# A change to a kernel

A Trainium2 kernel in raw Bass. Each change is traced through the code before it is run; then its result is given, and at the end why.

## The inputs

From the reference program:

~~~python
D_MODEL = 1024
BATCH = 1
SEQ = 512
DEPTH = 2
N_MIXERS = 3
N_HEADS = 8
HEAD_DIM = 128
WIDTH = N_HEADS * HEAD_DIM
ROPE_THETA = 10000.0
NORM_EPS = 1e-6
Q_BLOCK = 128
MOBA_BLOCK = 256
MOBA_TOPK = 3
MOBA_Q_CHUNK = 8
DIFF_SUB_DIM = HEAD_DIM // 2
DIFF_LAMBDA_STD = 0.1
kernel_name = "hybrid_moba_fox_diffattn_gated"
_drawn_inputs = setup_inputs
def setup_inputs(seed: int = 0) -> dict:
    key = jax.random.key(seed)
    ks = jax.random.split(key, 20)
    na, nbl, nc = _layers_of(0), _layers_of(1), _layers_of(2)
    f32 = jnp.float32
    w_in_scale = D_MODEL ** -0.5
    w_out_scale = WIDTH ** -0.5
    def gain(k, shape):
        return 1.0 + 0.02 * jax.random.normal(k, shape, f32)
    return {
        "x": jax.random.normal(ks[0], (BATCH, SEQ, D_MODEL), f32),
        "norm_g": gain(ks[1], (DEPTH, D_MODEL)),
        "w_out": jax.random.normal(ks[2], (DEPTH, WIDTH, D_MODEL), f32) * w_out_scale,
        "a_w_in": jax.random.normal(ks[3], (na, D_MODEL, 4 * WIDTH), f32) * w_in_scale,
        "a_q_norm": gain(ks[4], (na, HEAD_DIM)),
        "a_k_norm": gain(ks[5], (na, HEAD_DIM)),
        "b_w_in": jax.random.normal(ks[6], (nbl, D_MODEL, 4 * WIDTH + N_HEADS), f32) * w_in_scale,
        "b_f_bias": jax.random.uniform(ks[7], (nbl, N_HEADS), f32, minval=1.0, maxval=4.0),
        "b_q_norm": gain(ks[8], (nbl, HEAD_DIM)),
        "b_k_norm": gain(ks[9], (nbl, HEAD_DIM)),
        "c_w_in": jax.random.normal(ks[10], (nc, D_MODEL, 4 * WIDTH), f32) * w_in_scale,
        "c_q_norm": gain(ks[11], (nc, DIFF_SUB_DIM)),
        "c_k_norm": gain(ks[12], (nc, DIFF_SUB_DIM)),
        "c_lambda_q1": DIFF_LAMBDA_STD * jax.random.normal(ks[13], (nc, DIFF_SUB_DIM), f32),
        "c_lambda_k1": DIFF_LAMBDA_STD * jax.random.normal(ks[14], (nc, DIFF_SUB_DIM), f32),
        "c_lambda_q2": DIFF_LAMBDA_STD * jax.random.normal(ks[15], (nc, DIFF_SUB_DIM), f32),
        "c_lambda_k2": DIFF_LAMBDA_STD * jax.random.normal(ks[16], (nc, DIFF_SUB_DIM), f32),
        "c_subln": gain(ks[17], (nc, HEAD_DIM)),
    }
def setup_inputs(seed=0):
    import zlib
    import numpy as np
    out = dict(_drawn_inputs(seed))
    spreads = {}
    factors = {'norm_g': 5.593, 'a_q_norm': 8.0, 'a_k_norm': 8.0, 'b_q_norm': 8.0, 'b_k_norm': 8.0}
    for name, (base, spread) in spreads.items():
        noise = np.random.default_rng([zlib.crc32(name.encode()), seed]).standard_normal(out[name].shape)
        drawn = base * np.exp(spread * noise) if base else spread * noise
        out[name] = __import__('jax').numpy.asarray(drawn.astype(out[name].dtype))
    for name, factor in factors.items():
        out[name] = (out[name] * factor).astype(out[name].dtype)
    return out
~~~

## The kernel

This version passes the check below. Parts that the changes do not touch are left out, as marked.

~~~python
from contextlib import ExitStack
import concourse.bass as bass
import concourse.mybir as mybir
P = 128
SEQ = 512
DM = 1024
HEADS = 8
LAYERS = 2
TILES = SEQ // P
KC = DM // P
CH = SEQ // TILES * 4
OUT_CHUNKS = DM // CH
JOBS = HEADS + OUT_CHUNKS
RAW = 4
EPS = 1e-6
SCALE = float(P) ** -0.5
MASKED = -3.0e38
TRI = sum(P * (t + 1) for t in range(TILES))
F32 = mybir.dt.float32
F32R = mybir.dt.float32r
BF16 = mybir.dt.bfloat16
ALU = mybir.AluOpType
ACT = mybir.ActivationFunctionType
AX = mybir.AxisListType
S_AT = {3: (3, 0), 2: (4, 0), 1: (5, 0), 0: (5, 256)}
T_ORDER = (3, 2, 1, 0)
PT_AT = {0: (3, 0), 1: (4, 0), 2: (5, 0), 3: (5, 256)}
P_COL = {t: sum(P * (u + 1) for u in range(t)) for t in range(TILES)}
PT_COL = {j: sum(SEQ - P * i for i in range(j)) for j in range(TILES)}
PT_GROUPS = ((0,), (1,), (2, 3))
def build_trunk(nc, x, norm_g, w_out, a_w_in, a_q_norm, a_k_norm, b_w_in, b_f_bias, b_q_norm,
                b_k_norm, rope_cos, rope_sin, out):
    with ExitStack() as ctx:
        def sb(name, shape, dt=F32):
            return ctx.enter_context(nc.sbuf_tensor(name, shape, dt))
        def sem(name):
            return ctx.enter_context(nc.semaphore(name))
        xs = sb("xs", [P, TILES, DM])
        hT_hi = sb("hT_hi", [P, KC, SEQ], F32R)
        hT_lo = sb("hT_lo", [P, KC, SEQ], F32R)
        w_raw = sb("w_raw", [P, RAW, CH])
        w_hi = sb("w_hi", [P, 2, KC, CH], F32R)
        w_lo = sb("w_lo", [P, 2, KC, CH], F32R)
        yT_hi = sb("yT_hi", [P, HEADS, SEQ], F32R)
        yT_lo = sb("yT_lo", [P, HEADS, SEQ], F32R)
        qkn = sb("qkn", [P, TILES, 2, P])
# ... lines 47 to 51 left out
        probs = sb("probs", [P, TRI])
# ... lines 53 to 80 left out
        banks = ctx.enter_context(nc.psum_tensor("banks", [P, 8, SEQ], F32))
        Z_BANK, QT_BANK, Y_BANK = 2, 6, 7
        LOGF_BANK, CUM_BANK = 3, 4
# ... lines 84 to 87 left out
        qk_gain_in = sem("qk_gain_in")
        raw_in = [sem(f"raw_in{n}") for n in range(RAW)]
        out_saved = sem("out_saved")
        const_steps = sem("const_steps")
        consts_set = sem("consts_set")
        tables_set = sem("tables_set")
        tri_set = sem("tri_set")
        whi_set = sem("whi_set")
        wlo_set = sem("wlo_set")
        xsq_set = sem("xsq_set")
        xms_set = sem("xms_set")
        xrs_set = sem("xrs_set")
        xn_set = sem("xn_set")
        hT_turned = sem("hT_turned")
        hThi_set = sem("hThi_set")
        hTlo_set = sem("hTlo_set")
# ... lines 104 to 108 left out
        rstd_set = sem("rstd_set")
        rot_set = sem("rot_set")
        qkn_set = sem("qkn_set")
# ... lines 112 to 140 left out
        block = ctx.enter_context(nc.Block())
        def wait(eng, s, n):
            if not isinstance(n, int) or n > 0:
                eng.wait_ge(s, n)
        def f32(ap):
            return ap.bitcast(F32)
        def bcast(ap, n):
            return ap.unsqueeze(1).broadcast_to([ap.shape[0], n, ap.shape[1]])
        def heads_loop(eng, layer, first, period, last):
            first(layer)
            period(layer, 0, 0)
            with eng.Fori(0, HEADS // 2 - 1) as i:
                for s in range(2):
                    period(layer, 2 * i + 1 + s, 1 - s)
            last(layer)
        @block.sync
        def _(sp):
            w_in = (a_w_in, b_w_in)
            def load_job(layer, h, src_of):
                j = JOBS * layer + h
                for k in range(KC):
                    wait(sp, wlo_set, KC * j + k - RAW + 1)
                    dst = w_raw[:, k % RAW, :]
                    src = src_of(k)
                    if len(src.shape) == 3:
                        dst = dst.rearrange("p (g n) -> p g n", n=P)
                    sp.dma_start(dst, src).then_inc(raw_in[k % RAW], 16)
            def head_src(layer, h):
                def src(k):
                    rows = w_in[layer][0, k * P:(k + 1) * P, 0:4 * DM].rearrange("p (g n) -> p g n", g=4)
                    return rows[:, :, bass.ds(h * P, P)]
                return src
            def out_src(layer, c):
                return lambda k: w_out[layer, k * P:(k + 1) * P, c * CH:(c + 1) * CH]
            for t in range(TILES):
                sp.dma_start(xs[:, t, :], x[0, t * P:(t + 1) * P, :]).then_inc(x_in[t], 16)
            load_job(0, 0, head_src(0, 0))
            for layer in range(LAYERS):
                with sp.Fori(1 - layer, HEADS) as h:
                    load_job(layer, h, head_src(layer, h))
                for c in range(OUT_CHUNKS):
                    load_job(layer, HEADS + c, out_src(layer, c))
                if layer + 1 < LAYERS:
                    sp.wait_ge(ylo_set, HEADS * (layer + 1))
                    sp.dma_start(gz[:, :, :].rearrange("p a n -> p (a n)"),
                                 norm_g[layer + 1].partition_broadcast(P)).then_inc(gain_in[layer + 1], 16)
                    sp.dma_start(cos_t[:, 0, 0, :], b_q_norm[0].partition_broadcast(P)).then_inc(qk_gain_in, 16)
                    sp.dma_start(cos_t[:, 0, 1, :], b_k_norm[0].partition_broadcast(P)).then_inc(qk_gain_in, 16)
            for t in range(TILES):
                sp.wait_ge(x_added, TILES * OUT_CHUNKS * (LAYERS - 1) + TILES * (OUT_CHUNKS - 1) + t + 1)
                sp.dma_start(out[0, t * P:(t + 1) * P, :], xs[:, t, :]).then_inc(out_saved, 16)
            sp.wait_ge(out_saved, 16 * TILES)
        @block.tensor
        def _(pe):
            def three(dst, pairs, first, last):
                n = len(pairs)
                for m, ((ah, al), (bh, bl)) in enumerate(pairs):
                    pe.matmul(dst, ah, bh, start=first and m == 0, stop=False)
                    pe.matmul(dst, ah, bl, start=False, stop=False)
                    mm = pe.matmul(dst, al, bh, start=False, stop=last and m == n - 1)
                return mm
            def turn_hidden(layer, t):
                n = TILES * layer + t
                buf = qkn[:, :, :, :].rearrange("p a b n -> p (a b n)") if t % 2 == 0 else probs[:, 0:DM]
                pe.wait_ge(xn_set, n + 1)
                for half in range(2):
                    wait(pe, hTlo_set, 2 * (n - 1) + half + 1)
                    for k in range(4):
                        c = half * 4 + k
                        mm = pe.transpose(banks[:, QT_BANK + half, k * P:(k + 1) * P],
                                          buf[:, c * P:(c + 1) * P], ident[:, :])
                    mm.then_inc(hT_turned, 1)
            def qkv(layer, h, slot, t):
                a = TILES * (HEADS * layer + h) + t
                if t == 0:
                    wait(pe, wlo_set, KC * (JOBS * layer + h + 1))
                if isinstance(h, int) and h == 0:
                    pe.wait_ge(hTlo_set, 2 * (TILES * layer + t + 1))
                wait(pe, vlo_set, a - 1)
                wait(pe, qkn_set, a - 1)
                mm = three(banks[:, t % 2, 0:3 * P],
                           [((hT_hi[:, k, t * P:(t + 1) * P], hT_lo[:, k, t * P:(t + 1) * P]),
                             (w_hi[:, slot, k, 0:3 * P], w_lo[:, slot, k, 0:3 * P])) for k in range(KC)],
                           True, True)
                mm.then_inc(a_done, 1)
            def zproj(layer, h, slot):
                g = HEADS * layer + h
                wait(pe, gate_set, g)
                mm = three(banks[:, Z_BANK, :],
                           [((w_hi[:, slot, k, 3 * P:], w_lo[:, slot, k, 3 * P:]),
                             (hT_hi[:, k, :], hT_lo[:, k, :])) for k in range(KC)], True, True)
                mm.then_inc(z_done, 1)
            def turn_qk(layer, h):
                g = HEADS * layer + h
                pe.wait_ge(qkn_set, TILES * (g + 1))
                wait(pe, qkTlo_set, 2 * g)
                wait(pe, y_gated, g)
                for m in range(2):
                    for t in range(TILES):
                        mm = pe.transpose(banks[:, QT_BANK + m, t * P:(t + 1) * P], qkn[:, t, m, :], ident[:, :])
                    mm.then_inc(qk_turned, 1)
            def scores(layer, h, s):
                g = HEADS * layer + h
                pe.wait_ge(qkTlo_set, 2 * (g + 1))
                wait(pe, pTlo_set, 3 * g)
                if layer == 1:
                    pe.wait_ge(c_set, 1)
                    pe.wait_ge(pick_set, h + 1)
                for t in T_ORDER:
# ... lines 250 to 262 left out
                    if t != 1:
                        mm.then_inc(s_done, 1)
            def turn_probs(layer, h):
                g = HEADS * layer + h
                pe.wait_ge(probs_set, TILES * (g + 1))
                for js in PT_GROUPS:
                    for j in js:
                        bank, col = PT_AT[j]
                        for t in range(j, TILES):
                            mm = pe.transpose(banks[:, bank, col + (t - j) * P:col + (t - j + 1) * P],
                                              probs[:, P_COL[t] + j * P:P_COL[t] + (j + 1) * P], ident[:, :])
                    mm.then_inc(p_turned, 1)
            def values(layer, h, s):
                g = HEADS * layer + h
                pe.wait_ge(pTlo_set, 3 * (g + 1))
                pe.wait_ge(vlo_set, TILES * (g + 1))
                wait(pe, qkTlo_set, 2 * (g + 1))
                parts = ((v_hi, pT_hi), (v_hi, pT_lo), (v_lo, pT_hi))
                work = [(0, *parts[0]), *((j, *ab) for j in range(1, TILES) for ab in parts),
                        (0, *parts[1]), (0, *parts[2])]
                for n, (j, a, b) in enumerate(work):
                    w = SEQ - j * P
                    mm = pe.matmul(banks[:, Y_BANK, j * P:SEQ], a[:, s, j, :], b[:, PT_COL[j]:PT_COL[j] + w],
                                   start=n == 0, stop=n == len(work) - 1)
                mm.then_inc(y_done, 1)
            def project(layer, c, t, ks, first, last):
                mm = three(banks[:, t, :],
                           [((yT_hi[:, k, t * P:(t + 1) * P], yT_lo[:, k, t * P:(t + 1) * P]),
                             (w_hi[:, c, k, :], w_lo[:, c, k, :])) for k in ks], first, last)
                if last:
                    mm.then_inc(o_done, 1)
            def logf():
                pe.wait_ge(wf_split, 2)
                for t in range(TILES):
                    mm = three(banks[:, LOGF_BANK, t * HEADS:(t + 1) * HEADS],
                               [((hT_hi[:, k, t * P:(t + 1) * P], hT_lo[:, k, t * P:(t + 1) * P]),
                                 (wf_hi[:, k, :], wf_lo[:, k, :])) for k in range(KC)], True, True)
                mm.then_inc(f_done, 1)
            def cumulate():
                pe.wait_ge(f_step, 4)
                pe.wait_ge(tri_set, 2)
                for t in range(TILES):
                    mm = pe.matmul(banks[0:HEADS, CUM_BANK, t * P:SEQ], flog[:, 3, t, :],
                                   sin_t[:, :, :, :].rearrange("p a b n -> p (a b n)")[:, 0:SEQ - t * P],
                                   start=t == 0, stop=t == TILES - 1)
                mm.then_inc(cum_done, 1)
            def first(layer):
                if layer == 0:
                    pe.wait_ge(consts_set, 1)
                    for t in range(TILES):
                        turn_hidden(layer, t)
                    qkv(layer, 0, 0, 0)
                else:
                    qkv(layer, 0, 0, 0)
                    turn_hidden(layer, TILES - 1)
                for t in range(1, TILES):
                    qkv(layer, 0, 0, t)
                if layer == 1:
                    logf()
                zproj(layer, 0, 0)
                if layer == 1:
                    cumulate()
                turn_qk(layer, 0)
            def period(layer, h, s):
                qkv(layer, h + 1, 1 - s, 0)
                scores(layer, h, s)
                qkv(layer, h + 1, 1 - s, 1)
                qkv(layer, h + 1, 1 - s, 2)
                turn_probs(layer, h)
                qkv(layer, h + 1, 1 - s, 3)
                values(layer, h, s)
                zproj(layer, h + 1, 1 - s)
                turn_qk(layer, h + 1)
            def last(layer):
# ... lines 337 to 340 left out
                scores(layer, h, 1)
                pe.wait_ge(wlo_set, KC * (JOBS * layer + HEADS + 1))
                pe.wait_ge(ylo_set, g - 1)
                pe.wait_ge(vlo_set, TILES * g)
# ... lines 345 to 352 left out
                for t in range(TILES):
                    project(layer, 0, t, [h], False, True)
                pe.wait_ge(wlo_set, KC * (JOBS * layer + HEADS + 2))
                for t in range(TILES):
                    pe.wait_ge(x_added, u + 1 + t)
# ... lines 358 to 363 left out
        def _(act):
# ... lines 365 to 369 left out
            act.dma_start(sin_t[:, :, 1, :], rope_sin.rearrange("(t p) n -> p t n", p=P)).then_inc(tables_in, 16)
            act.dma_start(wf_raw[:, :, :], b_w_in[0, :, 4 * DM:].rearrange("(k p) n -> p k n", p=P)).then_inc(small_in, 16)
            act.dma_start(fbias[:, :], b_f_bias[0].partition_broadcast(P)).then_inc(small_in, 16)
            def split_w(layer, h, slot, ks):
                j = JOBS * layer + h
                for k in ks:
                    if k == 0:
                        if isinstance(h, int) and h < 2:
                            wait(act, o_done, TILES * (OUT_CHUNKS * (layer - 1) + h + 1))
                        else:
                            wait(act, z_done, HEADS * layer + h - 1)
                    wait(act, raw_in[k % RAW], 16 * (2 * j + k // RAW + 1))
                    act.activation(w_hi[:, slot, k, :], w_raw[:, k % RAW, :], ACT.Copy).then_inc(whi_set, 1)
            def square_x(layer, t):
                n = TILES * layer + t
                if layer == 0:
                    act.wait_ge(x_in[t], 16)
                else:
                    act.wait_ge(x_added, TILES * OUT_CHUNKS * layer - TILES + t + 1)
                act.activation(hT_hi[:, :, t * P:(t + 1) * P], xs[:, t, :].rearrange("p (k n) -> p k n", k=KC),
                               ACT.Square, scale=DM ** -0.5, accum_out=ssx[:, t, 0:1]).then_inc(xsq_set, 1)
            def split_hidden(layer, t):
                n = TILES * layer + t
                for half in range(2):
                    act.wait_ge(hT_turned, 2 * n + half + 1)
                    act.activation(hT_hi[:, 4 * half:4 * half + 4, t * P:(t + 1) * P],
                                   banks[:, QT_BANK + half, :].rearrange("p (k n) -> p k n", k=4),
                                   ACT.Copy).then_inc(hThi_set, 1)
            def read_qkv(layer, h, s, t):
                a = TILES * (HEADS * layer + h) + t
                act.wait_ge(a_done, a + 1)
                wait(act, rstd_set, a - 1)
                wait(act, ssq_set, a - 1)
                for m in range(2):
                    sq = act.activation(junk[:, 2 * (t % 2) + m, :], banks[:, t % 2, m * P:(m + 1) * P],
                                        ACT.Square, scale=SCALE, accum_out=ssq[:, t % 2, m:m + 1])
                sq.then_inc(ssq_set, 1)
                act.activation(v_hi[:, s, t, :], banks[:, t % 2, 2 * P:3 * P], ACT.Copy).then_inc(vhi_set, 1)
            def split_qk(layer, h):
                g = HEADS * layer + h
                for m in range(2):
                    act.wait_ge(qk_turned, 2 * g + m + 1)
                    act.activation(qkT_hi[:, m, :], banks[:, QT_BANK + m, :], ACT.Copy).then_inc(qkThi_set, 1)
            def exps(layer, h):
                g = HEADS * layer + h
                wait(act, p_turned, 3 * g)
                for n, t in enumerate(T_ORDER):
                    bank, col = S_AT[t]
                    w = P * (t + 1)
                    act.wait_ge(max_set, TILES * g + (n + 1 if n < 2 else TILES))
                    act.activation(probs[:, P_COL[t]:P_COL[t] + w], banks[:, bank, col:col + w], ACT.Exp,
                                   bias=negmax[:, t:t + 1], accum_out=rowsum[:, t:t + 1]).then_inc(exp_set, 1)
            def split_probs(layer, h):
                g = HEADS * layer + h
                for n, js in enumerate(PT_GROUPS):
                    w = sum(SEQ - j * P for j in js)
                    c = PT_COL[js[0]]
                    act.wait_ge(p_turned, 3 * g + n + 1)
                    act.activation(pT_hi[:, c:c + w], banks[:, PT_AT[js[0]][0], 0:w], ACT.Copy).then_inc(pThi_set, 1)
            def split_y(layer, h):
                g = HEADS * layer + h
                act.wait_ge(y_gated, g + 1)
                act.activation(yT_hi[:, bass.ds(h, 1), :].rearrange("p a n -> p (a n)"), gz[:, 1, :],
                               ACT.Copy).then_inc(yhi_set, 1)
            def exp_z(layer, h):
                g = HEADS * layer + h
                act.wait_ge(z_done, g + 1)
                wait(act, gate_set, g)
                act.activation(gz[:, 0, :], banks[:, Z_BANK, :], ACT.Exp, scale=-1.0).then_inc(ez_set, 1)
            def first(layer):
                if layer == 0:
                    for t in range(TILES):
                        square_x(layer, t)
                        split_w(layer, 0, 0, (2 * t, 2 * t + 1))
                        split_hidden(layer, t)
                    act.wait_ge(small_in, 32)
                    act.activation(wf_hi[:, :, :], wf_raw[:, :, :], ACT.Copy).then_inc(wf_split, 1)
                    read_qkv(layer, 0, 0, 0)
                else:
                    read_qkv(layer, 0, 0, 0)
                    split_hidden(layer, TILES - 1)
                for t in range(1, TILES):
                    split_w(layer, 1, 1, (2 * t - 2, 2 * t - 1))
                    read_qkv(layer, 0, 0, t)
                split_w(layer, 1, 1, (6, 7))
                if layer == 1:
                    act.wait_ge(f_step, 2)
                    act.activation(flog[:, 1, :, :], flog[:, 1, :, :], ACT.Exp, scale=-1.0).then_inc(f_act, 1)
                    act.wait_ge(f_step, 3)
                    act.activation(flog[:, 2, :, :], flog[:, 1, :, :], ACT.Ln).then_inc(f_act, 1)
                exp_z(layer, 0)
                if layer == 1:
                    act.wait_ge(cum_done, 1)
                    act.wait_ge(consts_set, 1)
                    act.activation(crows[0:HEADS, :], banks[0:HEADS, CUM_BANK, :], ACT.Copy,
                                   scale=-1.0).then_inc(chi_set, 1)
                split_qk(layer, 0)
            def period(layer, h, s):
                read_qkv(layer, h + 1, 1 - s, 0)
                exps(layer, h)
                split_w(layer, h + 2, s, (0, 1))
                read_qkv(layer, h + 1, 1 - s, 1)
                split_w(layer, h + 2, s, (2, 3))
                read_qkv(layer, h + 1, 1 - s, 2)
                split_probs(layer, h)
                split_w(layer, h + 2, s, (4, 5, 6, 7))
                read_qkv(layer, h + 1, 1 - s, 3)
                split_y(layer, h)
                split_qk(layer, h + 1)
                exp_z(layer, h + 1)
            def last(layer):
                h = HEADS - 1
                exps(layer, h)
                split_w(layer, h + 2, 1, (0, 1, 2, 3))
                split_probs(layer, h)
                split_w(layer, h + 2, 1, (4, 5, 6, 7))
                split_y(layer, h)
                if layer + 1 < LAYERS:
                    for t in range(TILES):
                        split_w(layer + 1, 0, 0, (2 * t, 2 * t + 1))
                        square_x(layer + 1, t)
                        if t >= 1:
                            split_hidden(layer + 1, t - 1)
            for layer in range(LAYERS):
                heads_loop(act, layer, first, period, last)
        @block.vector
        def _(dve):
            def norm_x(layer, t):
                n = TILES * layer + t
                buf = qkn[:, :, :, :].rearrange("p a b n -> p (a b n)") if t % 2 == 0 else probs[:, 0:DM]
                dve.wait_ge(xrs_set, n + 1)
                dve.wait_ge(gain_in[layer], 16)
                wait(dve, hT_turned, 2 * (n - 1))
                dve.scalar_tensor_tensor(out=buf, in0=xs[:, t, :], scalar=ssx[:, t, 1:2],
                                         in1=gz[:, :, :].rearrange("p a n -> p (a n)"),
                                         op0=ALU.mult, op1=ALU.mult).then_inc(xn_set, 1)
            def split_hidden(layer, t):
                n = TILES * layer + t
                for half in range(2):
                    dve.wait_ge(hThi_set, 2 * n + half + 1)
                    dst = slice(4 * half, 4 * half + 4), slice(t * P, (t + 1) * P)
                    dve.tensor_tensor(hT_lo[:, dst[0], dst[1]],
                                      banks[:, QT_BANK + half, :].rearrange("p (k n) -> p k n", k=4),
                                      f32(hT_hi[:, dst[0], dst[1]]), ALU.subtract).then_inc(hTlo_set, 1)
            def rope_tables():
                dve.wait_ge(tables_in, 64)
                dve.tensor_scalar(gains[:, 0, :], gains[:, 0, :], SCALE, None, ALU.mult).then_inc(tables_set, 1)
                dve.wait_ge(tables_set, 1)
                half = P // 2
                for m in range(2):
                    dve.tensor_tensor(cos_t[:, :, m, :], cos_t[:, :, 1, :], bcast(gains[:, m, :], TILES), ALU.mult)
                    for a in range(2):
                        last = dve.tensor_tensor(sin_t[:, :, m, a * half:(a + 1) * half],
                                                 sin_t[:, :, 1, a * half:(a + 1) * half],
                                                 bcast(gains[:, m, (1 - a) * half:(2 - a) * half], TILES), ALU.mult)
                last.then_inc(tables_set, 1)
            def rot_steps(layer, h, t):
                return 3 * (TILES * h + t) if layer == 0 else 3 * TILES * HEADS + TILES * h + t
            def read_qkv(layer, h, s, t):
                a = TILES * (HEADS * layer + h) + t
                qk = banks[:, t % 2, 0:2 * P].rearrange("p (m n) -> p m n", m=2)
                r = rot_steps(layer, h, t)
                dve.wait_ge(vhi_set, a + 1)
                wait(dve, qkn_set, a)
                if layer == 0:
                    dve.tensor_tensor(rot[:, 0], qk, cos_t[:, t], ALU.mult).then_inc(rot_set, 1)
                    swapped = banks[:, t % 2, 0:2 * P].rearrange("p (m a n) -> p m a n", m=2, a=2)[:, :, ::-1, :]
                    dve.tensor_tensor(rot[:, 1].rearrange("p m (a n) -> p m a n", a=2), swapped,
                                      sin_t[:, t].rearrange("p m (a n) -> p m a n", a=2), ALU.mult).then_inc(rot_set, 1)
                else:
                    dve.tensor_tensor(rot[:, 0], qk, cos_t[:, 0], ALU.mult).then_inc(rot_set, 1)
                dve.tensor_tensor(v_lo[:, s, t, :], banks[:, t % 2, 2 * P:3 * P], f32(v_hi[:, s, t, :]),
                                  ALU.subtract).then_inc(vlo_set, 1)
                if layer == 0:
                    dve.wait_ge(rot_set, r + 2)
                    dve.tensor_tensor(rot[:, 0], rot[:, 0], rot[:, 1], ALU.add).then_inc(rot_set, 1)
            def norm_qk(layer, h, t):
                a = TILES * (HEADS * layer + h) + t
                dve.wait_ge(rot_set, rot_steps(layer, h, t) + (3 if layer == 0 else 1))
                dve.wait_ge(rstd_set, a + 1)
                for m in range(2):
                    last = dve.tensor_scalar(qkn[:, t, m, :], rot[:, 0, m, :], rstd[:, t % 2, m:m + 1], None, ALU.mult)
                last.then_inc(qkn_set, 1)
            def split_qk(layer, h):
                g = HEADS * layer + h
                for m in range(2):
                    dve.wait_ge(qkThi_set, 2 * g + m + 1)
                    dve.tensor_tensor(qkT_lo[:, m, :], banks[:, QT_BANK + m, :], f32(qkT_hi[:, m, :]),
                                      ALU.subtract).then_inc(qkTlo_set, 1)
            def maxima(layer, h):
                g = HEADS * layer + h
                wait(dve, exp_set, TILES * g)
                for n, t in enumerate(T_ORDER):
                    bank, col = S_AT[t]
                    dve.wait_ge(s_done, 3 * g + min(n, 2) + 1)
                    dve.tensor_reduce(negmax[:, t:t + 1], banks[:, bank, col:col + P * (t + 1)], AX.X, ALU.max,
                                      negate=True).then_inc(max_set, 1)
            def normalise(layer, h):
                g = HEADS * layer + h
                for n, t in enumerate(T_ORDER):
                    dve.wait_ge(exp_set, TILES * g + n + 1)
                    dve.reciprocal(rinv[:, t:t + 1], rowsum[:, t:t + 1]).then_inc(rinv_set, 1)
                for n, t in enumerate(T_ORDER):
                    p = probs[:, P_COL[t]:P_COL[t] + P * (t + 1)]
                    dve.wait_ge(rinv_set, TILES * g + n + 1)
                    dve.tensor_scalar(p, p, rinv[:, t:t + 1], None, ALU.mult).then_inc(probs_set, 1)
            def split_probs(layer, h):
                g = HEADS * layer + h
                for n, js in enumerate(PT_GROUPS):
                    w = sum(SEQ - j * P for j in js)
                    c = PT_COL[js[0]]
                    dve.wait_ge(pThi_set, 3 * g + n + 1)
                    dve.tensor_tensor(pT_lo[:, c:c + w], banks[:, PT_AT[js[0]][0], 0:w], f32(pT_hi[:, c:c + w]),
                                      ALU.subtract).then_inc(pTlo_set, 1)
            def gate_y(layer, h):
                g = HEADS * layer + h
                dve.wait_ge(y_done, g + 1)
                dve.wait_ge(gate_set, g + 1)
                dve.tensor_tensor(gz[:, 1, :], banks[:, Y_BANK, :], gz[:, 1, :], ALU.mult).then_inc(y_gated, 1)
                dve.wait_ge(yhi_set, g + 1)
                row = bass.ds(h, 1)
                dve.tensor_tensor(yT_lo[:, row, :].rearrange("p a n -> p (a n)"), gz[:, 1, :],
                                  f32(yT_hi[:, row, :].rearrange("p a n -> p (a n)")),
                                  ALU.subtract).then_inc(ylo_set, 1)
            def silu(layer, h):
                g = HEADS * layer + h
                dve.wait_ge(ez_set, g + 1)
                dve.tensor_scalar(gz[:, 0, :], gz[:, 0, :], 1.0, None, ALU.add).then_inc(ez1_set, 1)
            def silu_part(layer, h, n):
                g = HEADS * layer + h
                part = gz[:, 0, n * P:(n + 1) * P]
                if n == 0:
                    dve.wait_ge(ez1_set, 5 * g + 1)
                dve.reciprocal(part, part).then_inc(ez1_set, 1)
                if n == 3:
                    dve.wait_ge(ez1_set, 5 * g + 5)
                    wait(dve, ylo_set, g)
                    dve.tensor_tensor(gz[:, 1, :], banks[:, Z_BANK, :], gz[:, 0, :], ALU.mult).then_inc(gate_set, 1)
            def set_pick(h, s):
                wait(dve, s_done, 3 * (HEADS + h - 1))
                dve.tensor_scalar(pick[:, s, :], ident[:, :], 0.0, onehot[:, bass.ds(h, 1)],
                                  ALU.mult, ALU.add).then_inc(pick_set, 1)
            def add_unit(layer, u):
                c, t = divmod(u, TILES)
                n = TILES * OUT_CHUNKS * layer + u
                dve.wait_ge(o_done, n + 1)
                part = xs[:, t, c * CH:(c + 1) * CH]
                dve.tensor_tensor(part, banks[:, t, :], part, ALU.add).then_inc(x_added, 1)
            def log_sigmoid():
                f, e, ln, lf = (flog[:, n] for n in range(4))
                dve.wait_ge(f_done, 1)
                dve.tensor_tensor(f, banks[:, LOGF_BANK, 0:TILES * HEADS].rearrange("p (t h) -> p t h", t=TILES),
                                  bcast(fbias[:, :], TILES), ALU.add).then_inc(f_step, 1)
                dve.wait_ge(f_step, 1)
                dve.scalar_tensor_tensor(out=e, in0=f, scalar=-1.0, in1=f, op0=ALU.mult,
                                         op1=ALU.max).then_inc(f_step, 1)
                dve.wait_ge(f_act, 1)
                dve.tensor_scalar(e, e, 1.0, None, ALU.add).then_inc(f_step, 1)
                dve.wait_ge(f_act, 2)
                dve.scalar_tensor_tensor(out=lf, in0=f, scalar=0.0, in1=ln, op0=ALU.min,
                                         op1=ALU.subtract).then_inc(f_step, 1)
            def first(layer):
                if layer == 0:
                    for t in range(TILES):
                        norm_x(layer, t)
                        if t == 0:
                            rope_tables()
                        split_hidden(layer, t)
                    dve.wait_ge(small_in, 32)
                    dve.wait_ge(wf_split, 1)
                    dve.tensor_tensor(wf_lo[:, :, :], wf_raw[:, :, :], f32(wf_hi[:, :, :]),
                                      ALU.subtract).then_inc(wf_split, 1)
                    dve.wait_ge(wf_split, 2)
                    dve.wait_ge(tables_set, 2)
                    read_qkv(layer, 0, 0, 0)
                    norm_qk(layer, 0, 0)
                else:
                    dve.wait_ge(qk_gain_in, 32)
                    dve.tensor_scalar(cos_t[:, 0, 0, :], cos_t[:, 0, 0, :], SCALE, None, ALU.mult).then_inc(tables_set, 1)
                    dve.wait_ge(tables_set, 3)
                    read_qkv(layer, 0, 0, 0)
                    norm_qk(layer, 0, 0)
                    split_hidden(layer, TILES - 1)
                for t in range(1, TILES):
                    read_qkv(layer, 0, 0, t)
                    norm_qk(layer, 0, t)
                if layer == 1:
                    log_sigmoid()
                    dve.wait_ge(consts_set, 1)
                    set_pick(0, 0)
                if layer == 1:
                    dve.wait_ge(chi_set, 1)
                    dve.scalar_tensor_tensor(out=crows[32:32 + HEADS, :], in0=banks[0:HEADS, CUM_BANK, :], scalar=-1.0,
                                             in1=f32(crows[0:HEADS, :]), op0=ALU.mult,
                                             op1=ALU.subtract).then_inc(c_set, 1)
                split_qk(layer, 0)
            def period(layer, h, s):
                read_qkv(layer, h + 1, 1 - s, 0)
                silu(layer, h)
                norm_qk(layer, h + 1, 0)
                maxima(layer, h)
                silu_part(layer, h, 0)
                normalise(layer, h)
                read_qkv(layer, h + 1, 1 - s, 1)
                silu_part(layer, h, 1)
                silu_part(layer, h, 2)
                norm_qk(layer, h + 1, 1)
                split_probs(layer, h)
                silu_part(layer, h, 3)
                read_qkv(layer, h + 1, 1 - s, 2)
                norm_qk(layer, h + 1, 2)
                read_qkv(layer, h + 1, 1 - s, 3)
                gate_y(layer, h)
                norm_qk(layer, h + 1, 3)
                if layer == 1:
                    set_pick(h + 1, 1 - s)
                split_qk(layer, h + 1)
            def last(layer):
# ... lines 688 to 696 left out
                for u in range(TILES * OUT_CHUNKS):
                    add_unit(layer, u)
                    t = u - TILES
                    if layer + 1 < LAYERS and t >= 0:
                        norm_x(layer + 1, t)
                        if t >= 1:
                            split_hidden(layer + 1, t - 1)
            for layer in range(LAYERS):
                heads_loop(dve, layer, first, period, last)
        @block.gpsimd
        def _(pool):
            def split_w(layer, h, slot, ks):
                j = JOBS * layer + h
                for k in ks:
                    wait(pool, whi_set, KC * j + k + 1)
                    pool.tensor_tensor(w_lo[:, slot, k, :], w_raw[:, k % RAW, :], f32(w_hi[:, slot, k, :]),
                                       ALU.subtract).then_inc(wlo_set, 1)
            def rstd_x(layer, t):
                n = TILES * layer + t
                pool.wait_ge(xsq_set, n + 1)
                pool.tensor_tensor(msx[:, t:t + 1], ssx[:, t, 0:1], eps[:, 0:1], ALU.add).then_inc(xms_set, 1)
                pool.wait_ge(xms_set, n + 1)
                pool.tensor_tensor(ssx[:, t, 1:2], msx[:, t:t + 1], power[:, 0:1],
                                   ALU.pow).then_inc(xrs_set, 1)
            def rstd_qk(layer, h, t):
                a = TILES * (HEADS * layer + h) + t
                pool.wait_ge(ssq_set, a + 1)
                wait(pool, qkn_set, a - 1)
                pool.tensor_tensor(msq[:, t % 2, :], ssq[:, t % 2, :], eps[:, :], ALU.add).then_inc(msq_set, 1)
                pool.wait_ge(msq_set, a + 1)
                pool.tensor_tensor(rstd[:, t % 2, :], msq[:, t % 2, :], power[:, :], ALU.pow).then_inc(rstd_set, 1)
# ... lines 728 to 742 left out
            pool.wait_ge(const_steps, 2)
            pool.affine_select(out=onehot[:, :], in_=onehot[:, :], compare_op=ALU.not_equal, fill=1.0, base=-32,
                               pattern=[[-1, HEADS]], channel_multiplier=1).then_inc(consts_set, 1)
            pool.wait_ge(consts_set, 1)
            def first(layer):
                if layer == 0:
                    for t in range(TILES):
                        rstd_x(layer, t)
                        split_w(layer, 0, 0, (2 * t, 2 * t + 1))
                else:
                    tri = sin_t[:, :, :, :].rearrange("p a b n -> p (a b n)")[:, 0:SEQ]
                    pool.wait_ge(qkn_set, TILES * HEADS)
                    pool.memset(tri, 1.0).then_inc(tri_set, 1)
                    pool.wait_ge(tri_set, 1)
                    pool.affine_select(out=tri, in_=tri, compare_op=ALU.is_ge, fill=0.0, base=0,
                                       pattern=[[1, SEQ]], channel_multiplier=-1).then_inc(tri_set, 1)
                rstd_qk(layer, 0, 0)
                for t in range(1, TILES):
                    split_w(layer, 1, 1, (2 * t - 2, 2 * t - 1))
                    rstd_qk(layer, 0, t)
                split_w(layer, 1, 1, (6, 7))
            def period(layer, h, s):
                rstd_qk(layer, h + 1, 0)
                split_w(layer, h + 2, s, (0, 1))
                rstd_qk(layer, h + 1, 1)
                split_w(layer, h + 2, s, (2, 3))
                rstd_qk(layer, h + 1, 2)
                split_w(layer, h + 2, s, (4, 5, 6, 7))
                rstd_qk(layer, h + 1, 3)
            def last(layer):
                split_w(layer, HEADS + 1, 1, range(KC))
                if layer + 1 < LAYERS:
                    for t in range(TILES):
                        split_w(layer + 1, 0, 0, (2 * t, 2 * t + 1))
                        rstd_x(layer + 1, t)
            for layer in range(LAYERS):
                heads_loop(pool, layer, first, period, last)
_INS = ["x", "norm_g", "w_out", "a_w_in", "a_q_norm", "a_k_norm", "b_w_in", "b_f_bias", "b_q_norm", "b_k_norm"]
_OUT = ((1, SEQ, DM), "float32")
def rope_constants():
    import numpy as np
    half = P // 2
    inv = 1.0 / np.float32(10000.0) ** (np.arange(0, P, 2, dtype=np.float32) / np.float32(P))
    ang = np.arange(SEQ, dtype=np.float32)[:, None] * inv.astype(np.float32)[None, :]
    cos, sin = np.cos(ang).astype(np.float32), np.sin(ang).astype(np.float32)
    assert cos.shape == (SEQ, half)
    return np.concatenate([cos, cos], 1), np.concatenate([-sin, sin], 1)
def kernel(**inputs):
# ... lines 791 to 797 left out
    for name, a in given.items():
        arrays[f"in_{name}_dram"] = a
        args.append(nc.dram_tensor(f"in_{name}_dram", a.shape, mybir.dt.from_np(a.dtype), kind="ExternalInput").ap())
    shape, dtype = _OUT
    args.append(nc.dram_tensor("out_0_dram", shape, mybir.dt.from_np(np.dtype(dtype)), kind="ExternalOutput").ap())
# ... lines 803 to 806 left out
~~~

## The check

Each version is built for the chip and then run in the instruction-level simulator with its race detector on. The run must end, and the outputs must be finite and agree with the reference within bounds. A version can fail by a data race, a semaphore race, a deadlock, NaN or inf, wrong values, a read of memory that it has not written, or a refusal by the build. The simulator fills memory that was never written with NaN and refuses most reads of bytes that still belong to an earlier tile. The race detector takes semaphore waits and drains, with what follows from them, as order. Queue order serves between TensorE's matmuls and transposes, except in the row-tile case below; on another engine it does not order a compute instruction's write after an earlier compute instruction's read, whatever the distance. It also counts as data races, when nothing orders them, two engines on one PSUM bank and 32-partition quadrant, reads included; two matmuls from different row tiles of one tiling mode into one bank and quadrant; and two Pool instructions in which different Q7 cores both read or both write the same 16 partitions, the cores being counted from each operand's start partition. A wait on an engine's compute instruction covers its earlier compute instructions. Most reads of SBUF or PSUM bytes last written under another tensor's name are refused, padding included.

## Change 1, to the kernel above

~~~diff
--- before.py
+++ after.py
@@ -94,6 +94,7 @@
         tri_set = sem("tri_set")
         whi_set = sem("whi_set")
         wlo_set = sem("wlo_set")
+        wlo_odd = sem("wlo_odd")
         xsq_set = sem("xsq_set")
         xms_set = sem("xms_set")
         xrs_set = sem("xrs_set")
@@ -156,15 +157,20 @@
         @block.sync
         def _(sp):
             w_in = (a_w_in, b_w_in)
-            def load_job(layer, h, src_of):
+            def load_job(layer, h, src_of, between={}):
                 j = JOBS * layer + h
                 for k in range(KC):
-                    wait(sp, wlo_set, KC * j + k - RAW + 1)
+                    if isinstance(j, int) and j == 0 and k % 2 and k >= RAW:
+                        sp.wait_ge(wlo_odd, (k - RAW) // 2 + 1)
+                    else:
+                        wait(sp, wlo_set, KC * j + k - RAW + 1)
                     dst = w_raw[:, k % RAW, :]
                     src = src_of(k)
                     if len(src.shape) == 3:
                         dst = dst.rearrange("p (g n) -> p g n", n=P)
                     sp.dma_start(dst, src).then_inc(raw_in[k % RAW], 16)
+                    if k in between:
+                        load_x(between[k])
             def head_src(layer, h):
                 def src(k):
                     rows = w_in[layer][0, k * P:(k + 1) * P, 0:4 * DM].rearrange("p (g n) -> p g n", g=4)
@@ -172,9 +178,11 @@
                 return src
             def out_src(layer, c):
                 return lambda k: w_out[layer, k * P:(k + 1) * P, c * CH:(c + 1) * CH]
-            for t in range(TILES):
+            def load_x(t):
                 sp.dma_start(xs[:, t, :], x[0, t * P:(t + 1) * P, :]).then_inc(x_in[t], 16)
-            load_job(0, 0, head_src(0, 0))
+            load_x(0)
+            load_job(0, 0, head_src(0, 0), between={3: 1, 5: 2, 7: 3})
+            sp.wait_ge(wlo_odd, KC // 2)
             for layer in range(LAYERS):
                 with sp.Fori(1 - layer, HEADS) as h:
                     load_job(layer, h, head_src(layer, h))
@@ -212,16 +220,19 @@
                     mm.then_inc(hT_turned, 1)
             def qkv(layer, h, slot, t):
                 a = TILES * (HEADS * layer + h) + t
-                if t == 0:
+                first_tile = isinstance(a, int) and a == 0
+                if t == 0 and not first_tile:
                     wait(pe, wlo_set, KC * (JOBS * layer + h + 1))
                 if isinstance(h, int) and h == 0:
                     pe.wait_ge(hTlo_set, 2 * (TILES * layer + t + 1))
                 wait(pe, vlo_set, a - 1)
                 wait(pe, qkn_set, a - 1)
-                mm = three(banks[:, t % 2, 0:3 * P],
-                           [((hT_hi[:, k, t * P:(t + 1) * P], hT_lo[:, k, t * P:(t + 1) * P]),
-                             (w_hi[:, slot, k, 0:3 * P], w_lo[:, slot, k, 0:3 * P])) for k in range(KC)],
-                           True, True)
+                for k in range(KC):
+                    if first_tile:
+                        pe.wait_ge(wlo_odd if k % 2 else wlo_set, k // 2 + 1 if k % 2 else k + 2)
+                    mm = three(banks[:, t % 2, 0:3 * P],
+                               [((hT_hi[:, k, t * P:(t + 1) * P], hT_lo[:, k, t * P:(t + 1) * P]),
+                                 (w_hi[:, slot, k, 0:3 * P], w_lo[:, slot, k, 0:3 * P]))], k == 0, k == KC - 1)
                 mm.then_inc(a_done, 1)
             def zproj(layer, h, slot):
                 g = HEADS * layer + h
@@ -309,13 +320,13 @@
             def first(layer):
                 if layer == 0:
                     pe.wait_ge(consts_set, 1)
-                    for t in range(TILES):
-                        turn_hidden(layer, t)
-                    qkv(layer, 0, 0, 0)
-                else:
-                    qkv(layer, 0, 0, 0)
+                    turn_hidden(layer, 0)
+                qkv(layer, 0, 0, 0)
+                if layer == 1:
                     turn_hidden(layer, TILES - 1)
                 for t in range(1, TILES):
+                    if layer == 0:
+                        turn_hidden(layer, t)
                     qkv(layer, 0, 0, t)
                 if layer == 1:
                     logf()
@@ -438,19 +449,28 @@
                 act.activation(gz[:, 0, :], banks[:, Z_BANK, :], ACT.Exp, scale=-1.0).then_inc(ez_set, 1)
             def first(layer):
                 if layer == 0:
-                    for t in range(TILES):
-                        square_x(layer, t)
-                        split_w(layer, 0, 0, (2 * t, 2 * t + 1))
-                        split_hidden(layer, t)
+                    square_x(layer, 0)
+                    split_w(layer, 0, 0, (0, 1))
+                    split_hidden(layer, 0)
+                    split_w(layer, 0, 0, (2, 3))
+                    square_x(layer, 1)
+                    split_w(layer, 0, 0, (4, 5, 6, 7))
+                    split_hidden(layer, 1)
                     act.wait_ge(small_in, 32)
                     act.activation(wf_hi[:, :, :], wf_raw[:, :, :], ACT.Copy).then_inc(wf_split, 1)
                     read_qkv(layer, 0, 0, 0)
+                    for t in range(1, TILES):
+                        if t + 1 < TILES:
+                            square_x(layer, t + 1)
+                            split_hidden(layer, t + 1)
+                        split_w(layer, 1, 1, (2 * t - 2, 2 * t - 1))
+                        read_qkv(layer, 0, 0, t)
                 else:
                     read_qkv(layer, 0, 0, 0)
                     split_hidden(layer, TILES - 1)
-                for t in range(1, TILES):
-                    split_w(layer, 1, 1, (2 * t - 2, 2 * t - 1))
-                    read_qkv(layer, 0, 0, t)
+                    for t in range(1, TILES):
+                        split_w(layer, 1, 1, (2 * t - 2, 2 * t - 1))
+                        read_qkv(layer, 0, 0, t)
                 split_w(layer, 1, 1, (6, 7))
                 if layer == 1:
                     act.wait_ge(f_step, 2)
@@ -482,8 +502,8 @@
                 exps(layer, h)
                 split_w(layer, h + 2, 1, (0, 1, 2, 3))
                 split_probs(layer, h)
+                split_y(layer, h)
                 split_w(layer, h + 2, 1, (4, 5, 6, 7))
-                split_y(layer, h)
                 if layer + 1 < LAYERS:
                     for t in range(TILES):
                         split_w(layer + 1, 0, 0, (2 * t, 2 * t + 1))
@@ -511,6 +531,11 @@
                     dve.tensor_tensor(hT_lo[:, dst[0], dst[1]],
                                       banks[:, QT_BANK + half, :].rearrange("p (k n) -> p k n", k=4),
                                       f32(hT_hi[:, dst[0], dst[1]]), ALU.subtract).then_inc(hTlo_set, 1)
+            def split_w_odd(ks):
+                for k in ks:
+                    dve.wait_ge(whi_set, k + 1)
+                    dve.tensor_tensor(w_lo[:, 0, k, :], w_raw[:, k % RAW, :], f32(w_hi[:, 0, k, :]),
+                                      ALU.subtract).then_inc(wlo_odd, 1)
             def rope_tables():
                 dve.wait_ge(tables_in, 64)
                 dve.tensor_scalar(gains[:, 0, :], gains[:, 0, :], SCALE, None, ALU.mult).then_inc(tables_set, 1)
@@ -630,11 +655,13 @@
                                          op1=ALU.subtract).then_inc(f_step, 1)
             def first(layer):
                 if layer == 0:
-                    for t in range(TILES):
-                        norm_x(layer, t)
-                        if t == 0:
-                            rope_tables()
-                        split_hidden(layer, t)
+                    norm_x(layer, 0)
+                    split_hidden(layer, 0)
+                    split_w_odd((1, 3))
+                    norm_x(layer, 1)
+                    split_w_odd((5, 7))
+                    split_hidden(layer, 1)
+                    rope_tables()
                     dve.wait_ge(small_in, 32)
                     dve.wait_ge(wf_split, 1)
                     dve.tensor_tensor(wf_lo[:, :, :], wf_raw[:, :, :], f32(wf_hi[:, :, :]),
@@ -643,6 +670,12 @@
                     dve.wait_ge(tables_set, 2)
                     read_qkv(layer, 0, 0, 0)
                     norm_qk(layer, 0, 0)
+                    for t in range(1, TILES):
+                        if t + 1 < TILES:
+                            norm_x(layer, t + 1)
+                            split_hidden(layer, t + 1)
+                        read_qkv(layer, 0, 0, t)
+                        norm_qk(layer, 0, t)
                 else:
                     dve.wait_ge(qk_gain_in, 32)
                     dve.tensor_scalar(cos_t[:, 0, 0, :], cos_t[:, 0, 0, :], SCALE, None, ALU.mult).then_inc(tables_set, 1)
@@ -650,10 +683,9 @@
                     read_qkv(layer, 0, 0, 0)
                     norm_qk(layer, 0, 0)
                     split_hidden(layer, TILES - 1)
-                for t in range(1, TILES):
-                    read_qkv(layer, 0, 0, t)
-                    norm_qk(layer, 0, t)
-                if layer == 1:
+                    for t in range(1, TILES):
+                        read_qkv(layer, 0, 0, t)
+                        norm_qk(layer, 0, t)
                     log_sigmoid()
                     dve.wait_ge(consts_set, 1)
                     set_pick(0, 0)
@@ -705,12 +737,12 @@
                 heads_loop(dve, layer, first, period, last)
         @block.gpsimd
         def _(pool):
-            def split_w(layer, h, slot, ks):
+            def split_w(layer, h, slot, ks, by=1):
                 j = JOBS * layer + h
                 for k in ks:
                     wait(pool, whi_set, KC * j + k + 1)
                     pool.tensor_tensor(w_lo[:, slot, k, :], w_raw[:, k % RAW, :], f32(w_hi[:, slot, k, :]),
-                                       ALU.subtract).then_inc(wlo_set, 1)
+                                       ALU.subtract).then_inc(wlo_set, by)
             def rstd_x(layer, t):
                 n = TILES * layer + t
                 pool.wait_ge(xsq_set, n + 1)
@@ -746,9 +778,10 @@
             pool.wait_ge(consts_set, 1)
             def first(layer):
                 if layer == 0:
-                    for t in range(TILES):
-                        rstd_x(layer, t)
-                        split_w(layer, 0, 0, (2 * t, 2 * t + 1))
+                    rstd_x(layer, 0)
+                    split_w(layer, 0, 0, (0, 2), by=2)
+                    rstd_x(layer, 1)
+                    split_w(layer, 0, 0, (4, 6), by=2)
                 else:
                     tri = sin_t[:, :, :, :].rearrange("p a b n -> p (a b n)")[:, 0:SEQ]
                     pool.wait_ge(qkn_set, TILES * HEADS)
@@ -758,6 +791,8 @@
                                        pattern=[[1, SEQ]], channel_multiplier=-1).then_inc(tri_set, 1)
                 rstd_qk(layer, 0, 0)
                 for t in range(1, TILES):
+                    if layer == 0 and t + 1 < TILES:
+                        rstd_x(layer, t + 1)
                     split_w(layer, 1, 1, (2 * t - 2, 2 * t - 1))
                     rstd_qk(layer, 0, t)
                 split_w(layer, 1, 1, (6, 7))
~~~

### Trace

1. The hunks in order.
 - A new semaphore `wlo_odd`.
 - SP `load_job`: for job 0 and odd k >= 4 it waits on `wlo_odd`; x tiles 1 to 3 load after k = 3, 5, 7; then SP waits `wlo_odd` >= 4.
 - PE `qkv`: a per-k wait for the first tile, and `three` is called per k.
 - PE `first`: `turn_hidden(t)` is interleaved with `qkv`.
 - ACT `first`: layer 0 reordered. ACT `last`: `split_y` moves before `split_w` (4..7).
 - DVE: `split_w_odd` writes `w_lo[:,0,k]`; layer 0 `first` is reordered.
 - Pool: `by=2` on even chunks; layer 0 `first` is reordered.

2. `wlo_set` totals. Pool runs k = 0,2,4,6 with by=2, giving 2,4,6,8, so the job 0 total stays 8 and later thresholds keep their numbers. A wait for KC*1 = 8 formerly meant every chunk; now it covers even chunks only. SP in job 0: k=4 waits `wlo_set` >= 1, met by chunk 0. k=5 waits `wlo_odd` >= 1, chunk 1. k=6 waits `wlo_set` >= 3, met at 4, chunk 2. k=7 waits `wlo_odd` >= 2, chunk 3. Each frees the right `w_raw` slot.

3. Job 1 on SP: k=0 waits 8+0-3 = 5, met at 6 (chunk 4, slot 0). k=1 waits 6, whereas slot 1 held chunk 5; `sp.wait_ge(wlo_odd, KC // 2)` before the loop covers it and chunk 7. k=2 waits 7, met at 8 (chunk 6). k=3 waits 8. In the Fori j is symbolic or at least 10, so `isinstance(j, int) and j == 0` is true only for job 0. `between={}` is never mutated, and `load_x` is defined before the first call.

4. ACT reads of `w_raw` wait `raw_in[k % 4] >= 16*(2j + k//4 + 1)`: k=5 waits 32. ACT is also a reader of the raw slot; is it done before the reload? Pool or DVE subtracted after `whi_set`, and SP waits on that subtraction. `whi_set` increments come from ACT in order k = 0..7, so `whi_set` >= k+1 names chunk k.

5. PE first tile: even k waits `wlo_set` >= k+2: k=0 needs 2, k=2 needs 4, k=6 needs 8. Odd k waits `wlo_odd` >= k//2+1: 1,2,3,4. All exact. `w_hi` follows by transitivity. For t >= 1 on head 0 PE queue order follows, and the waits persist. `start` is k==0 with m==0 only, `stop` at k==7: the same flags as the former single call. If a is 0, t=0 and h=0; other calls keep the old wait, and later jobs have all eight splits by Pool.

6. WAR on w_lo slot 0 for DVE: first writes only. Head 2's Pool write to slot 0 comes after `whi_set` of job 2, where ACT waited `z_done` >= 1, and zproj 0 follows all qkv of head 0. Are the DVE write and Pool overwrite ordered? PE waited `wlo_odd` 4, so yes.

7. Hidden tile t on PE: `turn_hidden(0,t)` waits `xn_set` t+1 and `hTlo_set` >= 2(t-1)+half+1, writes banks 6 and 7. qkv t waits `hTlo_set` >= 2(t+1). Emission: th0, qkv0, th1, qkv1, th2, qkv2, th3, qkv3. qkv0 uses bank 0, qkv1 bank 1; no clash with 6/7.

8. Could the buffers collide now? `norm_x` even tiles use `qkn` (all 4*2*128 = 1024 columns), odd tiles use `probs[:,0:1024]`. `norm_qk(0,0,t)` writes `qkn[:, t]`, and is now interleaved. DVE order: norm_x 0, split 0, odd(1,3), norm_x 1, odd(5,7), split 1, rope, read_qkv 0, norm_qk 0 (writes `qkn[:,0]`, columns 0..255), norm_x 2 (writes all of `qkn`).

9. That is an overlap: `norm_qk(layer, 0, 0)` stores head 0's normalised q and k of tile 0 in `qkn[:, 0, 0:2, :]`. Next in the loop, t=1: `norm_x(layer, t + 1)` has n=2, `t % 2 == 0`, so `buf` is `qkn[:, :, :, :]` flattened, 1024 columns, covering `qkn[:, 0]`. Is `qkn[:,0]` consumed first? Its consumer is `turn_qk(layer, 0)`, which comes after zproj at the end of PE `first`, waiting `qkn_set` >= 4. So the tile 0 values are gone before the transpose. Does any line rewrite them? Later writes by `norm_qk` for t=1,2,3 touch `qkn[:,1]`, `[:,2]`, `[:,3]` only. `qkn[:,0]` then holds normalised hidden columns 0..255 of x tile 2.

10. Is the overwrite a race first? `norm_x(2)` after `norm_qk(0)` on DVE is write after write on one in-order queue with strict FIFO. The check says that queue order outside TensorE does not order a write after an earlier read; for write after write it names nothing. `norm_x(2)` waits `xrs_set` >= 3, `gain_in`, `hT_turned` >= 2. `xrs_set` 3 comes from Pool `rstd_x(0,2)`, emitted after `rstd_qk(0,0)`; the latter waits `ssq_set` 1. `norm_qk(0)` increments `qkn_set` 1, which `read_qkv(0,0,0,1)` waits, but that is after `norm_x(2)`. So the pair is not covered by a semaphore; VectorE FIFO with its drain is the only order. Other readers: PE's transposes of tile 0 from `qkn` finish at `hT_turned` 2, waited.

11. Other orderings there: `norm_qk(0,1)` writes `qkn[:,1]` while PE may read `qkn` for `turn_hidden` 2? `split_hidden(2)` precedes it on DVE and waits `hThi_set` 6, which follows `hT_turned` 6, so the transposes are done. `norm_x(3)` uses probs, waits `hT_turned` >= 4. `norm_x(2)` runs before `read_qkv(1)`.

12. Deadlock test: ACT after `read_qkv(0)` does square_x 2, split_hidden 2 (waits `hT_turned` 5), split_w(1: 0,1), read_qkv 1. Pool: rstd_qk 0, rstd_x 2, split_w, rstd_qk 1. PE th1 after qkv0, ACT `split_hidden(1)` waits `hT_turned` 3. qkv0 needs ACT chunks 6,7, issued before it, and DVE odd (5,7), issued before `split_hidden(1)`. DVE norm_x 1 needs rstd_x 1, Pool after chunk 2, needing `square_x(1)`, ACT after chunk 3. x tile 1 loads after SP k=3. SP k=4..7 need chunks 0..3. No cycle. `norm_x(2)` needs ACT square_x 2 after read_qkv 0, met. In PE, th2 waits `xn_set` 3 after qkv1, but qkv1 waits `vlo_set` >= 0 and `qkn_set` >= 0, no block. qkv2 waits `vlo_set` 1, met.

13. ACT `square_x(2)` writes `hT_hi` tile 2 columns while PE reads tile 0 or 1: disjoint. In `last`, `split_y` earlier waits `y_gated`; the PE lines of `last` are partly left out, but values for head 7 need vlo, pTlo and an O chunk 0 wait (`wlo_set` through job 8, k up to 7), whose ACT splits precede in the period; job 9's splits are not needed for y by the printed lines.

14. Weighing: the overwrite of step 9 happens on every schedule with FIFO VectorE. The tile 0 queries and keys of head 0, layer 0 become rows of x tile 2, finite, with sizes set by `norm_g` at 5.593, without the rope. Head 0's attention then differs visibly in the scores, and so the output. A hang is not indicated. A detector report on the write-after-write pair is possible but rests on an order the check does not deny. The forecast is finite, wrong values.

Verdict before the run: it gives wrong values (chance of passing: 4 in 100).

### Result

The version failed with a data race.

~~~text
RaceCondition: Single-core race (core 0)
WRITE(qkn) without proper synchronization with prior op WRITE(qkn) which is DVE instruction #23, but this WRITE is only synchronized with DVE instructions through #22.
Prior Instruction I-3415 : DVE TensorScalarPtr wait:S[rstd_set]>=1 out=[dt.float32@qkn_set:[[1024, 128], [1, 128]]] in=[dt.float32@rot_set:[[512, 128], [1, 128]], dt.float32@rstd_set:[[4, 128], [1, 1]]] op0=AluOpType.mult reverse0=False op1=AluOpType.bypass reverse1=False apply_transpose=False is_tensor_scalar_addr=False is_scalar_tensor_tensor=False is_tensor_tensor_scan=False negate_second_output=False 
Current Instruction I-3420 : DVE TensorScalarPtr wait:S[hT_turned]>=2 out=[dt.float32@qkn_set:[[1024, 128], [1, 1024]]] in=[dt.float32@xs_set+2048:[[4096, 128], [1, 1024]], dt.float32@ssx_set+5:[[8, 128], [1, 1]], dt.float32@gz_set:[[1024, 128], [1, 1024]]] op0=AluOpType.mult reverse0=False op1=AluOpType.mult reverse1=False apply_transpose=False is_tensor_scalar_addr=False is_scalar_tensor_tensor=True is_tensor_tensor_scan=False negate_second_output=False  update:S[xn_set]++1
~~~

## Trying a fix

Step 9 found this overwrite. I-3420, waiting only for hT_turned >= 2, is norm_x(0, 2) over 1024 columns of qkn; I-3415 is norm_qk(0, 0, 0), whose tile must survive until turn_qk. Tile 2 of layer 0 needs another buffer; a wait alone would keep the loss.

~~~diff
--- before.py
+++ after.py
@@ -210,5 +210,6 @@
             def turn_hidden(layer, t):
                 n = TILES * layer + t
-                buf = qkn[:, :, :, :].rearrange("p a b n -> p (a b n)") if t % 2 == 0 else probs[:, 0:DM]
+                in_qkn = t == 0 or (layer > 0 and t % 2 == 0)
+                buf = qkn[:, :, :, :].rearrange("p a b n -> p (a b n)") if in_qkn else probs[:, 0:DM]
                 pe.wait_ge(xn_set, n + 1)
                 for half in range(2):
@@ -517,5 +518,6 @@
             def norm_x(layer, t):
                 n = TILES * layer + t
-                buf = qkn[:, :, :, :].rearrange("p a b n -> p (a b n)") if t % 2 == 0 else probs[:, 0:DM]
+                in_qkn = t == 0 or (layer > 0 and t % 2 == 0)
+                buf = qkn[:, :, :, :].rearrange("p a b n -> p (a b n)") if in_qkn else probs[:, 0:DM]
                 dve.wait_ge(xrs_set, n + 1)
                 dve.wait_ge(gain_in[layer], 16)
~~~

Layer 0 now sends tiles 1 to 3 through probs, so none of layer 0's norm_x calls follows norm_qk into qkn. The new risk is reuse of probs before PE has read it. split_hidden(t - 1) on DVE precedes norm_x(t) and waits hThi_set >= 2t, which follows hT_turned >= 2t, so both reuses are ordered without a new wait. Layer 1 keeps its buffers. A second fault that the first hid is the remaining doubt. Chance of passing: 89 in 100.

The patched version passed the check.

The run confirms that moving layer 0's tile 2 to `probs` closes the race without a new wait and that the values agree; the patched version was not run on a chip. It cures the fault. It gives up tile 2's separate buffer, though `split_hidden(1)` already stood before `norm_x(2)`. "waiting only for hT_turned >= 2" is too narrow: `norm_x` also waits on `xrs_set` and `gain_in[layer]`. No other printed place needs mending.

## Why change 1 failed

The deciding rule is the check's: waits and drains, with what follows from them, count as order, and queue order serves between TensorE's matmuls and transposes, except in the row-tile case. Two overlapping VectorE writes therefore need a semaphore path or a drain between them, and this pair had neither. Before the change, layer 0's `norm_x` calls all preceded `norm_qk(layer, 0, 0)`, with `split_hidden`'s `hThi_set` waits between.

A chip would be harmed by the code alone: `turn_qk(layer, 0)` reads `qkn[:, 0]` later, so even in queue order it gets hidden data.

The trace in hindsight. Step 9 found the overlapping pair, and step 10 showed that no semaphore covers it. Step 10 then went wrong with "for write after write it names nothing", and step 14 with "an order the check does not deny". The sentence on a write after an earlier read is no licence for write after write. The Trainium skill's VectorE page also says that the DRAIN after each operation is not a data-visibility fence, so "FIFO with its drain" could not stand in for a wait. The race stops the run before values are compared.

Step 3 leaves out layer 0's output jobs, where `j` is 8 and 9, plain integers outside the Fori. They are not 0, so its conclusion stands.

To carry over. When a reordering interleaves two uses of one scratch buffer on VectorE, look for a semaphore path or a drain between each overlapping pair of writes, and for the last reader of the first write. Queue order alone on VectorE does not count as order between two overlapping writes in this check.
